# A change to a kernel

A Trainium2 kernel in raw Bass. Each change is traced through the code before it is run; then its result is given, and at the end why.

## The inputs

From the reference program:

~~~python
D_MODEL = 1024
BATCH = 1
SEQ = 256
DEPTH = 2
CHUNK = 64
QBLOCK = 128
HG_HEADS = 4
HG_DK = 128
HG_DV = 128
HG_WIDTH = HG_HEADS * HG_DK
SA_HEADS = 8
SA_DH = 64
SA_WIDTH = SA_HEADS * SA_DH
SA_LATENT = 128
IDX_HEADS = 4
IDX_DIM = 64
TOPK_MAX = 256
SB_HEADS = 8
SB_DH = 64
SB_WIDTH = SB_HEADS * SB_DH
N_BRANCH = 3
BRANCH_WIDTH = 512
D_FF = 2816
N_EXPERTS = 8
TOP_K_EXPERTS = 2
D_FF_EXPERT = 2816
N_DENSE = (DEPTH + 1) // 2
N_MOE = DEPTH // 2
PLE_DIM = 256
EPS = 1e-6
IN_SPLITS = (HG_WIDTH, HG_WIDTH, HG_HEADS * HG_DV, HG_HEADS * HG_DV,
             SA_WIDTH, SA_LATENT, IDX_HEADS * IDX_DIM, IDX_DIM, IDX_HEADS,
             SB_WIDTH, SB_WIDTH, SB_WIDTH, N_BRANCH * D_MODEL)
IN_WIDTH = sum(IN_SPLITS)
kernel_name = "hybrid_hgrn2_dsa_stickbreak_moe_block"
F32 = jnp.float32
_drawn_inputs = setup_inputs
def setup_inputs(seed: int = 0) -> dict:
    key = jax.random.key(seed)
    ks = jax.random.split(key, 24)
    D = D_MODEL
    def nrm(k, shape, fan_in):
        return jax.random.normal(k, shape, F32) * (fan_in ** -0.5)
    def gain(k, shape):
        return 1.0 + 0.02 * jax.random.normal(k, shape, F32)
    return {
        "x": jax.random.normal(ks[0], (BATCH, SEQ, D), F32),
        "p": jax.random.normal(ks[1], (DEPTH, BATCH, SEQ, PLE_DIM), F32),
        "lb_param": 0.1 * jax.random.normal(ks[2], (DEPTH, HG_WIDTH), F32),
        "norm_mix": gain(ks[3], (DEPTH, D)),
        "w_in": nrm(ks[4], (DEPTH, D, IN_WIDTH), D),
        "hg_onorm": gain(ks[5], (DEPTH, HG_DV)),
        "sa_cnorm": gain(ks[6], (DEPTH, SA_LATENT)),
        "sa_wk": nrm(ks[7], (DEPTH, SA_LATENT, SA_DH), SA_LATENT),
        "sa_wv": nrm(ks[8], (DEPTH, SA_LATENT, SA_DH), SA_LATENT),
        "w_branch": nrm(ks[9], (DEPTH, N_BRANCH, BRANCH_WIDTH, D), BRANCH_WIDTH),
        "w_out": nrm(ks[10], (DEPTH, D, D), D),
        "norm_ffn": gain(ks[11], (DEPTH, D)),
        "dense_wg": nrm(ks[12], (N_DENSE, D, D_FF), D),
        "dense_wu": nrm(ks[13], (N_DENSE, D, D_FF), D),
        "dense_wd": nrm(ks[14], (N_DENSE, D_FF, D), D_FF),
        "moe_router": nrm(ks[15], (N_MOE, D, N_EXPERTS), D),
        "moe_wg": nrm(ks[16], (N_MOE, N_EXPERTS, D, D_FF_EXPERT), D),
        "moe_wu": nrm(ks[17], (N_MOE, N_EXPERTS, D, D_FF_EXPERT), D),
        "moe_wd": nrm(ks[18], (N_MOE, N_EXPERTS, D_FF_EXPERT, D), D_FF_EXPERT),
        "norm_ple": gain(ks[19], (DEPTH, D)),
        "ple_gate": nrm(ks[20], (DEPTH, D, D), D),
        "ple_proj": nrm(ks[21], (DEPTH, PLE_DIM, D), PLE_DIM),
        "norm_final": gain(ks[22], (D,)),
    }
def setup_inputs(seed=0):
    import zlib
    import numpy as np
    out = dict(_drawn_inputs(seed))
    spreads = {}
    factors = {'lb_param': 5.36,
     'hg_onorm': 3.237,
     'sa_cnorm': 3.633,
     'norm_ple': 6.096,
     'norm_final': 2.832}
    for name, (base, spread) in spreads.items():
        noise = np.random.default_rng([zlib.crc32(name.encode()), seed]).standard_normal(out[name].shape)
        drawn = base * np.exp(spread * noise) if base else spread * noise
        out[name] = __import__('jax').numpy.asarray(drawn.astype(out[name].dtype))
    for name, factor in factors.items():
        out[name] = (out[name] * factor).astype(out[name].dtype)
    return out
~~~

## The kernel

This version passes the check below. Parts that the changes do not touch are left out, as marked.

~~~python
import concourse.bass as bass
from concourse import mybir
from contextlib import ExitStack
P = 128
SEQ, D = 256, 1024
DEPTH = 2
NT = SEQ // P
KC = D // P
WIDTH = 512
HG_H, SA_H, SB_H, DH, IDX_H = 4, 8, 8, 64, 4
TOPK = 64
FF = 2816
FS = 256
NS = FF // FS
NE = 8
# ... lines 16 to 43 left out
def build(nc, x, p, lb_param, norm_mix, w_in, hg_onorm, sa_cnorm, sa_wk, sa_wv, w_branch, w_out,
          norm_ffn, dense_wg, dense_wu, dense_wd, moe_router, moe_wg, moe_wu, moe_wd, norm_ple,
          ple_gate, ple_proj, norm_final, out):
    f32, f32r, i32, u32, u8 = (mybir.dt.float32, mybir.dt.float32r, mybir.dt.int32, mybir.dt.uint32,
                               mybir.dt.uint8)
    ALU, ACT, AX = mybir.AluOpType, mybir.ActivationFunctionType, mybir.AxisListType
    ctx = ExitStack()
    with ctx:
        def sb(name, cols, dt=f32):
            return ctx.enter_context(nc.sbuf_tensor(name, [P, cols], dt))
        def sem(name):
            return ctx.enter_context(nc.semaphore(name))
        h = sb("h", NT * D)
        whi, wlo = sb("whi", WR * GRAN, f32r), sb("wlo", WR * GRAN, f32r)
        ahi, alo = sb("ahi", 5120, f32r), sb("alo", 5120, f32r)
        ARENA = RAW * GRAN + 18688
        arena = sb("arena", ARENA)
        ident, later, ones = sb("ident", P), sb("later", P), sb("ones", P)
        cnorm, wk2, wv2 = sb("cnorm", P), sb("wk2", P), sb("wv2", P)
        slots_iota = sb("slots_iota", P)
        masks = sb("masks", 8 * P, u8)
        router = sb("router", KC * NE)
        lbp = sb("lbp", 2 * HG_H)
        lb, oml = sb("lb", 2 * HG_H), sb("oml", 2 * HG_H)
        lbt = sb("lbt", 4 * HG_H)
        neg_half = sb("neg_half", 8)
        small = sb("small", 111)
        gains = sb("gains", 6 * KC + DEPTH)
        psel = ahi[:, 4608:4864]
# ... lines 73 to 78 stand in the diff
            return ps[:, b * 512 + off:b * 512 + off + n]
        def raw(slot):
            return arena[:, slot * GRAN:(slot + 1) * GRAN]
        WORK = RAW * GRAN
        ZHG = WORK + 6144
        T = ZHG + 4096
        def wk(off, n):
            return arena[:, off:off + n]
        def zs(i, t, n=512):
            base = WORK + (2 * i + t) * 512 if i < 5 else ZHG + (2 * (i - 5) + t) * 512
            if i >= 9:
                base = WORK + (2 * (i - 9) + t) * 512
            return arena[:, base:base + n]
        def gate(i):
            return arena[:, WORK + 1024 * i:WORK + 1024 * i + 1024]
        gain_row = wk(ZHG, D)
        gain_rows = wk(ZHG, P)
        squares_out = wk(T + 5120, NT * D)
        def u_nat(t):
            return wk(ZHG + 1024 + t * D, D)
# ... lines 99 to 140 left out
        v_nat, v_stored, slots_done, slots_ready = (sem("v_natural"), sem("v_stored"), sem("slots_done"),
                                                    sem("slots_ready"))
# ... lines 143 to 145 left out
                                                      sem("total_done"))
        last_combined, out_scaled = sem("last_combined"), [sem("out_scaled0"), sem("out_scaled1")]
        onehot, ct_done, ct_out = sem("onehot"), sem("combT_done"), sem("combT_out")
# ... lines 149 to 155 stand in the diff
        o_tokens, o_up, o_silu, o_ff, o_tr = (sem("over_tokens"), sem("over_up"), sem("over_silu"), sem("over_ff"),
                                              sem("over_ffT_psum"))
        over_pos = sem("over_pos")
# ... lines 159 to 185 left out
        for j in range(1, NS):
            ORDER += [("up", j, 0), ("up", j, 1), ("down", j - 1, 0)]
        ORDER += [("down", NS - 1, 0)]
        def ff_granule(k, part, wg, wu, down):
            kind, j, q = ORDER[k]
            if kind == "down":
                return wide(down(j))
            return [(part(a, j, q).rearrange("(c p) f -> p c f", p=P), "gu", i) for i, a in enumerate((wg, wu))]
# ... lines 194 to 218 left out
        def h_ready(layer, stage, half):
            return 6 * layer + 2 * ("out", "ffn", "ple").index(stage) + half + 1
        QT, KT, K0, K1, BETA, SCAN = T, T + 1024, T + 2048, T + 3072, T + 4096, T + 7168
        SQT, IQT, IKT, CT, KT2, VD = T, WORK, WORK + 512, T + 1792, T + 2048, T + 2304
        PB, PT0, PT1 = T + 4096, T + 7168, (T, T + 2944)
        ISC, RELU = (WORK + 5120, WORK + 5248), (WORK + 5504, WORK + 1024)
        HQ, HK, HF, HS, HACC, HCROSS, HSG, HGS = (T, T + 1024, T + 2048, T + 3072, T + 4096, T + 5120, T + 5632,
                                                  T + 6656)
        HX = (ZHG, ZHG + 1024)
        PNAT = T + 7936
        SA_PARTS = [(8, 128, 0, 0), (4, 256, 1024, 8), (4, 256, 2048, 12)]
        DSIL, DFF = T, T + 512
# ... lines 231 to 238 left out
        LOGITS, COMB, SEL, POS = T, T + 32, T + 64, T + 96
        TOP, GAP = T + 128, T + 160
        VO, FFTO = T + 3072, T + 4096
        SIL, FFN_, CPN, CSB, Y = T + 256, T + 512, T + 768, T + 1024, T + 1536
# ... lines 243 to 248 stand in the diff
            return ap.rearrange("p (b two m) -> p b two m", two=2, m=m)
        def width_of(n):
# ... lines 251 to 280 left out
        def _(sp):
            def split(n):
                sp.wait_ge(lo_ready, 2 * (n + 1))
            for n in range(M0):
                if n < 2:
                    for t in range(NT):
                        o = t * D + 512 * n
# ... lines 288 to 305 left out
            for m in range(N_MOE):
# ... lines 307 to 310 left out
                def down(j):
# ... lines 312 to 337 left out
        def _(pool):
            count = [0]
            def link(ins):
                count[0] += 1
                ins.then_inc(pool_chain, 1)
                pool.wait_ge(pool_chain, count[0])
# ... lines 344 to 347 left out
            pool.affine_select(out=ident[:, :], in_=ident[:, :], compare_op=ALU.not_equal, fill=1.0,
                               base=0, pattern=[[-1, P]], channel_multiplier=1).then_inc(pool_consts, 1)
            pool.affine_select(out=later[:, :], in_=later[:, :], compare_op=ALU.is_ge, fill=1.0,
                               base=0, pattern=[[-1, P]], channel_multiplier=1).then_inc(pool_consts, 1)
            pool.iota(slots_iota[:, :], [[1, P]], base=0, channel_multiplier=0,
                      allow_small_or_imprecise_dtypes=True).then_inc(pool_consts, 1)
            pool.iota(token_ids[:, :], [[P, NT]], base=0, channel_multiplier=1,
                      allow_small_or_imprecise_dtypes=True).then_inc(token_ids_ready, 1)
            def build_masks():
                pool.wait_ge(pool_consts, 4)
                mf = wk(T, 8 * P)
                link(pool.memset(mf, 0.0))
                link(pool.tensor_copy(mf[:, 0:P], ident[:, :]))
                for i in range(7):
# ... lines 362 to 364 left out
                    link(pool.affine_select(out=v, in_=v, compare_op=ALU.is_ge, fill=0.0, base=0,
                                            pattern=[[-2 * m, P // (2 * m)], [0, m]], channel_multiplier=1))
                    link(pool.affine_select(out=v, in_=v, compare_op=ALU.is_ge, fill=0.0, base=m - 1,
                                            pattern=[[2 * m, P // (2 * m)], [0, m]], channel_multiplier=-1))
                pool.tensor_copy(masks[:, :], mf).then_inc(pool_consts, 1)
            def inverse_root(src, dst, n, over, ready, value, done):
                pool.wait_ge(ready, value)
                link(pool.tensor_scalar(src, src, 1.0 / over, EPS, ALU.mult, ALU.add))
                pool.tensor_tensor(dst, src, neg_half[:, 0:n], ALU.pow).then_inc(done, 1)
            def norm(r):
                inverse_root(ss, rstd(r), 2, D, squares, 2 * (r + 1), rstd_ready)
            def gather_rows():
# ... lines 377 to 380 left out
                for e in range(1, NE):
                    pool.wait_ge(slots_ready, e)
                    pool.wait_ge(gathered, 2 * e)
# ... lines 384 to 389 stand in the diff
                inverse_root(ss, rstd(3 * DEPTH), 2, D, squares, 2 * 3 * DEPTH + 4, rstd_ready)
            def sb_mask(layer, part):
                keep, beta = wk(K0 if part != 1 else K1, 1024), wk(BETA + 1024 * part, 1024)
                for k, (a, fill) in enumerate(((keep, 1.0), (beta, 0.0))):
# ... lines 394 to 396 left out
                    pool.affine_select(out=v, in_=v, compare_op=ALU.is_gt, fill=fill, base=0,
# ... lines 398 to 418 left out
        def _(act):
            def copy(dst, src):
                return nc.scalar.activation(dst, src, ACT.Copy)
            def split_hi(ring, src, w):
                for o, v in zip(halves(whi, ring, w), halves(src, 0, w)):
                    copy(o, v).then_inc(hi_ready, 1)
# ... lines 425 to 444 left out
            def hi_of_transposes(kind, half, r=None):
                for b in range(2):
# ... lines 447 to 449 left out
                    if r is None:
                        copy(ahi[:, o:o + 512], src).then_inc(at_hi, 2)
# ... lines 452 to 473 left out
            def mixer(layer, i):
                if i <= 21 and i != 13 or i >= 31:
                    act.wait_ge(pe_step, layer * N_STEPS + i + 1)
                if i == 0:
                    act.wait_ge(pool_consts, 5)
                    copy(wk(QT, 1024), bank(4, 1024)).then_inc(act_step, 1)
# ... lines 480 to 483 left out
                elif i in (4, 6, 8):
# ... lines 485 to 487 left out
                    copy(wk(dst, 1024), bank(first, 1024)).then_inc(act_step, 1)
                elif i == 5:
                    copy(wk(IQT, 512), bank(4))
                    copy(wk(IKT, 256), bank(5, 256)).then_inc(act_step, 1)
# ... lines 492 to 501 left out
                elif i == 10:
                    copy(ahi[:, 2048:3072], bank(4, 1024)).then_inc(act_step, 1)
                elif i == 11:
                    copy(wk(SQT, 1024), bank(6, 1024)).then_inc(act_step, 1)
                elif i == 12:
                    copy(wk(KT2, 512), bank(6)).then_inc(act_step, 1)
                elif i == 14:
                    exps(layer, 0)
                elif i in (16, 17, 18):
                    copy(wk((PT0, PT1[0], PT1[1])[i - 16], 1024), bank((4, 6, 4)[i - 16], 1024)).then_inc(act_step, 1)
# ... lines 512 to 517 left out
                elif i == 21:
                    nc.scalar.activation(wk(HF, 1024), bank(4, 1024), ACT.Sigmoid).then_inc(hg_sig, 1)
                    nc.scalar.activation(wk(HK, 1024), bank(4, 1024), ACT.Sigmoid, scale=-1.0).then_inc(hg_sig, 1)
                    copy(wk(HQ, 1024), bank(6, 1024)).then_inc(act_step, 1)
# ... lines 522 to 534 left out
            for layer in range(DEPTH):
                base = layer * L1
# ... lines 537 to 548 left out
                for g in range(G_OUT):
                    if g in SLICE_DONE:
                        s = SLICE_DONE[g]
                        act.wait_ge(gemm_done, base + g + 1)
# ... lines 553 to 594 left out
                def hi_of_p():
                    act.wait_ge(pt_ready, layer + 1)
                    copy(ahi[:, PT[layer]:PT[layer] + 512], bank(6 - layer)).then_inc(pt_hi, 1)
# ... lines 598 to 619 left out
                if layer == 0:
                    for k, (kind, j, q) in enumerate(ORDER):
                        if kind == "up" and q == 1:
                            act.wait_ge(gemm_done, base + G_FF + k + 1)
# ... lines 624 to 631 left out
                        if i is not None:
                            act.wait_ge(d_tr, i + 1)
                            o = 2048 + 512 * (i % 2)
                            copy(ahi[:, o:o + 512], bank(turned_bank(i))).then_inc(d_thi, 1)
                        convert(base + G_FF + k + WR)
                else:
                    act.wait_ge(rstd_ready, 5)
                    act.wait_ge(hg_natural, 2)
                    act.wait_ge(gemm_done, base + G_FF)
                    for t in range(NT):
                        nc.scalar.activation(ahi[:, t * D:(t + 1) * D], u_nat(t), ACT.Copy, scale=rstd(4, t)).then_inc(v_hi, 1)
                    act.wait_ge(gap, 1)
                    for i, sign in enumerate((-1.0, 1.0)):
# ... lines 645 to 647 left out
                    convert(base + G_OUT + 3 + WR)
                    def xg_hi_of(q, half, value):
                        act.wait_ge(gathered, value)
                        copy(ahi[:, XG + q * 1024 + half * 512:XG + q * 1024 + half * 512 + 512],
                             bank(6 + half)).then_inc(xg_hi, 1)
                    def comb_out(q, value):
                        act.wait_ge(ct_done, value)
# ... lines 655 to 661 stand in the diff
                            n, s = M0 + e * PER_E + k, e * NS + j
                            if kind == "up" and part == 0 and j > 0:
                                act.wait_ge(m_tr, s)
# ... lines 665 to 670 left out
                                act.wait_ge(gemm_done, n + 1)
                                nc.scalar.activation(wk(SIL, FS), bank(s % 2, FS), ACT.Silu).then_inc(m_silu, 1)
                            if k == PER_E - 2:
# ... lines 674 to 692 stand in the diff
                    with overflow(act):
                        with act.Fori(0, NE * NS) as u:
                            act.wait_ge(o_up, u + 1)
                            nc.scalar.activation(wk(SIL, FS), bank(0, FS), ACT.Silu).then_inc(o_silu, 1)
                first = base + G_PLE0 if layer == 0 else M0 + N_MOE
# ... lines 698 to 711 left out
                else:
                    for half in range(2):
                        if half == 1:
                            gate_of(layer, 1)
                        for t in range(NT):
                            act.wait_ge(h_last, 2 * half + t + 1)
                            nc.scalar.activation(squares_out[:, (2 * half + t) * 512:(2 * half + t + 1) * 512],
                                                 h[:, t * D + half * 512:t * D + half * 512 + 512], ACT.Square,
# ... lines 720 to 724 left out
        def _(dve):
            V = nc.vector
            count = [0]
            def link(ins):
                count[0] += 1
                ins.then_inc(dve_chain, 1)
                dve.wait_ge(dve_chain, count[0])
# ... lines 732 to 757 left out
            def sb_scan(layer, part):
# ... lines 759 to 770 left out
                V.tensor_tensor(b, b, scan[:, :, 1:n + 1], ALU.mult).then_inc(dve_step, 1)
# ... lines 772 to 813 left out
            def hg_build(level):
# ... lines 815 to 817 left out
                V.tensor_tensor(xs[:, :, 1, :], q[:, :, 1, :], f[:, :, 1, :], ALU.mult).then_inc(hg_x, 1)
            def mixer(layer, i):
# ... lines 820 to 894 left out
                elif i < 30:
# ... lines 896 to 911 left out
                    if level == 0:
                        dve.wait_ge(hg_gsig, layer + 1)
                        V.tensor_tensor(wk(ZHG + 3072, 1024), wk(ZHG + 3072, 1024), wk(HGS, 1024), ALU.mult).then_inc(hg_gs, 1)
# ... lines 915 to 917 left out
                elif i == 31:
                    dve.wait_ge(act_step, upto(ACT_STEPS, layer, 31))
                    V.reduce_sum(hss, wk(HSG, 1024).rearrange("p (a v) -> p a v", v=P), AX.X).then_inc(hg_ss, 1)
# ... lines 921 to 924 left out
                    V.tensor_tensor(o, o, hrstd.unsqueeze(2).broadcast_to([P, 8, P]), ALU.mult).then_inc(dve_step, 1)
                elif i == 32:
                    dve.wait_ge(act_step, upto(ACT_STEPS, layer, 32))
                    V.scalar_tensor_tensor(out=alo[:, 4096:5120], in0=bank(4, 1024), scalar=onorm(layer),
                                           in1=ahi[:, 4096:5120].bitcast(f32), op0=ALU.mult, op1=ALU.subtract).then_inc(dve_step, 1)
# ... lines 930 to 934 left out
            def lower_bounds():
# ... lines 936 to 948 left out
                V.tensor_scalar(oml[:, :], lb[:, :], -1.0, 1.0, ALU.mult, ALU.add).then_inc(lb_done, 1)
            for layer in range(DEPTH):
                base = layer * L1
# ... lines 952 to 963 left out
                for g in range(G_OUT):
                    if g in SLICE_DONE and SLICE_DONE[g] < 9 and SLICE_DONE[g] != 5:
                        s = SLICE_DONE[g]
                        dve.wait_ge(gemm_done, base + g + 1)
                        if s == 0:
                            dve.wait_ge(rstd_ready, 3 * layer + 1)
                        V.tensor_scalar(zs(s, 1, SLICES[s][1]), bank(2 * (s % 2) + 1, SLICES[s][1]), rstd(3 * layer, 1), None,
                                        ALU.mult).then_inc(acc_out_dve, 1)
                    if g >= G_BR:
# ... lines 973 to 976 left out
                        dve.wait_ge(gemm_done, base + g + 1)
# ... lines 978 to 981 left out
                        if bi > 0:
                            dve.wait_ge(acc_out_dve, upto(DVE_OUT, layer, A_BR + g - G_BR))
                            m = zs(9 + half, 0, 1024)
                            add = V.tensor_tensor(m, m, gt, ALU.add)
                            if bi == 2:
                                add.then_inc(merged_ready, 1)
# ... lines 988 to 998 left out
                def add_out(half):
                    dve.wait_ge(gemm_done, base + G_OUT + 2 * half + 2)
# ... lines 1001 to 1008 left out
                def times_gain(half):
                    dve.wait_ge(gain_row_landed, 16)
                    dve.wait_ge(h_half, h_ready(1, "out", half))
                    V.tensor_tensor(wk(ZHG + 1024, 2 * D).rearrange("p (t f) -> p t f", t=NT)[:, :, half * 512:half * 512 + 512],
                                    h_half_of(half), gain_row[:, half * 512:half * 512 + 512].unsqueeze(1)
                                    .broadcast_to([P, NT, 512]), ALU.mult).then_inc(hg_natural, 1)
# ... lines 1015 to 1027 left out
                if layer == 0:
# ... lines 1029 to 1032 left out
                    for k, (kind, j, q) in enumerate(ORDER):
                        if kind == "up" and q == 1:
                            for t in range(NT):
                                dve.wait_ge(d_silu, 2 * j + t + 1)
                                V.scalar_tensor_tensor(out=wk(DFF + t * FS, FS), in0=bank(up_bank(j) + t, FS, FS), scalar=rstd(1, t),
                                                       in1=wk(DSIL + t * FS, FS), op0=ALU.mult, op1=ALU.mult).then_inc(d_ff, 1)
# ... lines 1039 to 1041 left out
                        if kind == "down" and j == NS - 1:
                            for half in range(2):
                                if half == 0:
                                    dve.wait_ge(down_half, 1)
                                else:
                                    dve.wait_ge(gemm_done, base + G_PLE0)
# ... lines 1048 to 1050 left out
                else:
# ... lines 1052 to 1060 left out
                    for t in range(NT):
                        link(V.max(wk(TOP + 8 * t, 8), wk(LOGITS + 8 * t, 8)))
                        last = V.max_index(wk(TOP + 16 + 8 * t, 8).bitcast(u32), wk(TOP + 8 * t, 8), wk(LOGITS + 8 * t, 8))
                    link(last)
                    def by_tile(off, n, k):
                        return wk(off, NT * k).rearrange("p (t k) -> p t k", k=k)[:, :, 0:n]
                    V.tensor_tensor(by_tile(GAP, 1, 1), by_tile(TOP, 2, 8)[:, :, 1:2], by_tile(TOP, 2, 8)[:, :, 0:1], ALU.subtract)                        .then_inc(gap, 1)
                    link(V.tensor_copy(by_tile(GAP + 4, 2, 2),
                                       wk(TOP + 16, 16).bitcast(u32).rearrange("p (t k) -> p t k", k=8)[:, :, 0:2]))
                    one, two = by_tile(GAP + 16, 8, 8), by_tile(GAP + 32, 8, 8)
                    for i, o in enumerate((one, two)):
                        last = V.tensor_tensor(o, slots_iota[:, 0:NE].unsqueeze(1).broadcast_to([P, NT, NE]),
                                               by_tile(GAP + 4, 2, 2)[:, :, i:i + 1].broadcast_to([P, NT, NE]), ALU.is_equal)
                    link(last)
                    V.tensor_tensor(by_tile(SEL, 8, 16), one, two, ALU.add).then_inc(sel_ready, 1)
                    dve.wait_ge(gap_exp, 1)
                    for i, o in enumerate((one, two)):
                        w = by_tile(GAP + 10 + 2 * i, 1, 1).broadcast_to([P, NT, NE])
                        last = V.tensor_tensor(o, o, w, ALU.mult)
                    link(last)
                    link(V.tensor_tensor(by_tile(COMB, 8, 16), one, two, ALU.add))
                    for t in range(NT):
                        dve.wait_ge(v_hi, t + 1)
                        V.scalar_tensor_tensor(out=alo[:, t * D:(t + 1) * D], in0=u_nat(t), scalar=rstd(4, t),
                                               in1=ahi[:, t * D:(t + 1) * D].bitcast(f32), op0=ALU.mult, op1=ALU.subtract)                            .then_inc(v_lo, 1)
                    dve.wait_ge(pos_done, 1)
                    link(V.tensor_copy(by_tile(POS, 8, 16), bank(1, 16).rearrange("p (t k) -> p t k", k=8)))
                    def place_tokens(e, done, weighted=False):
                        for t in range(NT):
                            V.tensor_scalar(psel[:, t * P:(t + 1) * P], slots_iota[:, :], col(POS + 16 * t, e),
                                            col(SEL + 16 * t, e), ALU.is_equal, ALU.mult).then_inc(done, 1)
                        for t in range(NT if weighted else 0):
                            V.tensor_scalar(wk(CPN + t * P, P), slots_iota[:, :], col(POS + 16 * t, e),
                                            col(COMB + 16 * t, e), ALU.is_equal, ALU.mult).then_inc(done, 1)
                    def col(first, e):
                        return arena[:, bass.ds(e + first, 1)] if not isinstance(e, int) else wk(first + e, 1)
                    def xg_lo_of(q, half, value):
                        dve.wait_ge(xg_hi, value)
                        o = slice(XG + q * 1024 + half * 512, XG + q * 1024 + half * 512 + 512)
                        lo_of(alo[:, o], bank(6 + half), ahi[:, o]).then_inc(xg_lo, 1)
                    def ffT_lo(s, value):
# ... lines 1102 to 1110 stand in the diff
                    def y_lo(ready, o, n):
                        dve.wait_ge(m_y, ready)
                        lo_of(y_lo_[:, o:o + n], bank(2 + o // 512, n), y_hi[:, o:o + n]).then_inc(m_ylo, 1)
                    place_tokens(0, onehot)
                    convert(base + G_OUT + 3 + WR)
# ... lines 1116 to 1118 left out
                    link(V.reduce_max(wk(GAP + 48, 1), bank(4, 8), AX.X))
                    V.tensor_copy(biggest[:, :], wk(GAP + 48, 1)).then_inc(pos_ready, 1)
                    for e in range(NE):
                        q = e % 2
                        for k, (kind, j, part) in enumerate(ORDER):
# ... lines 1124 to 1131 stand in the diff
                            if k == PER_E - 1 and e == NE - 1:
                                for half in range(2):
                                    y_lo(NE + half, 512 * half, 512)
                            convert(n + WR, (lambda: ffT_lo(s, s + 1)) if k == PER_E - 3 else None)
# ... lines 1136 to 1148 stand in the diff
                                xg_lo_of(1 - q, j - 8, 2 * e + j - 8 + 3)
                    for half in range(2):
                        dve.wait_ge(last_combined, half + 1)
                        for t in range(NT):
# ... lines 1153 to 1159 stand in the diff
                        last.then_inc(over_pos, 1)
                        dve.wait_ge(over_pos, 1)
                        with dve.Fori(0, NE) as e:
                            place_tokens(e, o_onehot, weighted=True)
                            V.memset(wk(Y, 1024), 0.0)
# ... lines 1165 to 1168 left out
                            with dve.Fori(0, NS) as j:
                                dve.wait_ge(o_silu, e * NS + j + 1)
                                V.tensor_tensor(wk(FFN_, FS), wk(SIL, FS), bank(0, FS, FS), ALU.mult).then_inc(o_ff, 1)
# ... lines 1172 to 1174 left out
                                V.tensor_tensor(wk(Y, 1024), wk(Y, 1024), bank(2, 1024), ALU.add).then_inc(o_y, 1)
                                dve.wait_ge(o_y, e * NS + j + 1)
                            for t in range(NT):
                                dve.wait_ge(o_combined, e * 2 + t + 1)
                                add_to_h(h[:, t * D:(t + 1) * D], bank(6, 1024)).then_inc(o_added, 1)
                            dve.wait_ge(o_added, e * 2 + 2)
                    V.memset(wk(GAP, 1), 0.0).then_inc(h_half, 2)
                first = base + G_PLE0 if layer == 0 else M0 + N_MOE
# ... lines 1183 to 1187 left out
                def gated(half, t=None):
# ... lines 1189 to 1191 left out
                    link(V.tensor_tensor(wk(T + o, n), wk(T + o, n), bank(PROJ[half] + (t or 0), n), ALU.mult))
                    if t is None:
                        return add_to_h(h_half_of(half), wk(T + o, n).rearrange("p (t f) -> p t f", t=NT))
                    return add_to_h(h[:, t * D + half * 512:t * D + half * 512 + 512], wk(T + o, n))
# ... lines 1196 to 1202 left out
                else:
                    convert(first + 2 + WR)
                    for half in range(2):
# ... lines 1206 to 1209 left out
                        for t in range(NT):
                            o = slice(half * 512, half * 512 + 512)
                            V.tensor_tensor(u_nat(t)[:, o], h[:, t * D + half * 512:t * D + half * 512 + 512], gain_row[:, o],
                                            ALU.mult).then_inc(u_ready, 1)
                    dve.wait_ge(u_ready, 4)
            dve.wait_ge(rstd_ready, 3 * DEPTH + 1)
            V.tensor_scalar(u_nat(0), u_nat(0), rstd(3 * DEPTH, 0), None, ALU.mult).then_inc(out_scaled[0], 1)
        @block.tensor
        def _(pe):
# ... lines 1219 to 1303 left out
            def mixer(layer, i):
# ... lines 1305 to 1343 left out
                elif i == 10:
# ... lines 1345 to 1347 left out
                    for pair in range(SB_H // 2):
                        two = []
# ... lines 1350 to 1457 left out
            for layer in range(DEPTH):
                base = layer * L1
# ... lines 1460 to 1544 left out
                else:
# ... lines 1546 to 1569 left out
                    def gather(half, ready, onehot_value, done):
                        pe.wait_ge(ready, onehot_value)
                        for c in range(4):
                            for t in range(NT):
                                o = bank(6 + half, P, c * P)
                                vc = t * D + (4 * half + c) * P
# ... lines 1576 to 1578 left out
                    def tokens_of_slots():
# ... lines 1580 to 1582 left out
                        last.then_inc(slots_done, 1)
                    def turn_rows(half):
                        for c in range(4):
                            last = TE.transpose(bank(6 + half, P, c * P), wk(XN + (4 * half + c) * P, P), ident[:, :])
                        last.then_inc(gathered, 1)
                    pe.wait_ge(token_ids_ready, 1)
                    def comb_transposed(done=ct_done, begun=None):
                        for t in range(NT):
                            src = psel[:, t * P:(t + 1) * P].bitcast(f32) if begun is None else wk(CPN + t * P, P)
                            last = TE.transpose(bank(5, P, t * P), src, ident[:, :])
                            if t == 0 and begun is not None:
                                last.then_inc(begun, 1)
                        last.then_inc(done, 1)
                    def combine_half(q, t, half, o):
# ... lines 1597 to 1606 stand in the diff
                                             start=True, stop=True)
                        last.then_inc(done, 1)
                    def transpose_ff(s):
                        for c in range(2):
                            last = TE.transpose(bank(4, P, c * P), wk(FFN_ + c * P, P), ident[:, :])
                        last.then_inc(m_tr, 1)
# ... lines 1613 to 1619 stand in the diff
                            n, s = M0 + e * PER_E + k, e * NS + j
                            if kind == "up":
                                if k < 2:
                                    pe.wait_ge(xg_hi, 2 * e + k + 1)
                                    pe.wait_ge(xg_lo, 2 * e + k + 1)
# ... lines 1625 to 1633 left out
                                pe.wait_ge(m_ff, s + 2)
                                transpose_ff(s + 1)
                            pe.wait_ge(m_thi, s + 1)
# ... lines 1637 to 1643 stand in the diff
                                        .then_inc(done, 1)
# ... lines 1645 to 1676 stand in the diff
                    with overflow(pe):
                        with pe.Fori(0, NE) as e:
                            pe.wait_ge(o_onehot, e * 4 + 4)
                            comb_transposed(o_ct, o_used)
# ... lines 1681 to 1687 left out
                            with pe.Fori(0, NS) as j:
# ... lines 1689 to 1707 left out
                                for half in range(2):
                                    for c in range(2):
                                        last = TE.matmul(bank(2 + half), wk(FFTO + c * P, P),
                                                         over[:, c * D + half * 512:c * D + half * 512 + 512],
# ... lines 1712 to 1752 left out
~~~

## The check

Each version is built for the chip and then run in the instruction-level simulator with its race detector on. The run must end, and the outputs must be finite and agree with the reference within bounds. A version can fail by a data race, a semaphore race, a deadlock, NaN or inf, wrong values, a read of memory that it has not written, or a refusal by the build. The simulator fills memory that was never written with NaN and refuses most reads of bytes that still belong to an earlier tile.

## Change 1, to the kernel above

~~~diff
--- before.py
+++ after.py
@@ -73,6 +73,8 @@
         biggest = sb("biggest", 1, i32)
         token_of = sb("token_of_slot", NE, u32)
         token_ids = sb("token_ids", NT)
+        row_of = sb("row_of_token", 2 * NT, u32)
+        y_dram = nc.dram_tensor("y_rows", ((NE - 1) * P, D), f32).ap()
         v_dram = nc.dram_tensor("v_rows", (SEQ, D), f32).ap()
         ps = ctx.enter_context(nc.psum_tensor("ps", [P, 8 * 512], f32))
         def bank(b, n=512, off=0):
@@ -149,7 +151,9 @@
         gathered, xg_hi, xg_lo = sem("gathered"), sem("xg_hi"), sem("xg_lo")
         m_silu, m_ff, m_tr, m_thi, m_tlo = (sem("moe_silu"), sem("moe_ff"), sem("moe_ffT"),
                                             sem("moe_ffT_hi"), sem("moe_ffT_lo"))
-        m_y, m_ylo, combined, comb_added = sem("moe_y"), sem("moe_y_lo"), sem("combined"), sem("comb_added")
+        m_y, m_ylo, comb_added = sem("moe_y"), sem("moe_y_lo"), sem("comb_added")
+        y_stored, rows_ready, rows_landed, rows_added = (sem("y_stored"), sem("rows_ready"), sem("rows_landed"),
+                                                         sem("rows_added"))
         stored = sem("stored")
         o_landed, o_used, o_onehot, o_gathered, o_ct = (sem("over_landed"), sem("over_used"), sem("over_onehot"),
                                                         sem("over_gathered"), sem("over_combT"))
@@ -243,6 +247,8 @@
         y_hi, y_lo_, place_t = ahi[:, 0:D], alo[:, 0:D], ahi[:, D:D + 512]
         VT = T + 3072
         XN = T + 4096
+        ROWS = (XN, T + 3072)
+        KEPT, BASE, PICK, SHARE = T + 128, T + 144, T, T + 224
         XG, FFT = 2048, 4096
         PT = (4096, XG)
         def blocks(ap, m):
@@ -384,6 +390,17 @@
                     pool.indirect_dma_start(out=wk(XN, D), out_offset=None, in_=v_dram[:, :],
                                             in_offset=bass.IndirectOffsetOnAxis(ap=token_of[:, e:e + 1], axis=0))\
                         .then_inc(tokens_landed, 16)
+                    pool.wait_ge(m_y, e)
+                    pool.dma_start(y_dram[(e - 1) * P:e * P, :], wk(Y, D)).then_inc(y_stored, 16)
+                pool.wait_ge(y_stored, 16 * (NE - 1))
+                pool.wait_ge(rows_ready, 1)
+                pool.wait_ge(gathered, 2 * NE)
+                for i in range(2 * NT):
+                    if i >= 2:
+                        pool.wait_ge(rows_added, i - 1)
+                    pool.indirect_dma_start(out=wk(ROWS[i % 2], D), out_offset=None, in_=y_dram[:, :],
+                                            in_offset=bass.IndirectOffsetOnAxis(ap=row_of[:, i:i + 1], axis=0))\
+                        .then_inc(rows_landed, 16)
             def last_norm():
                 pool.wait_ge(squares, 2 * 3 * DEPTH + 4)
                 link(pool.tensor_tensor(ss, last_ss[:, 0:2], last_ss[:, 2:4], ALU.add))
@@ -655,7 +672,6 @@
                         copy(place_t[:, q * 256:q * 256 + 256], bank(5, 256)).then_inc(ct_out, 1)
                     for half in range(2):
                         xg_hi_of(0, half, half + 1)
-                    comb_out(0, 1)
                     for e in range(NE):
                         q = e % 2
                         for k, (kind, j, part) in enumerate(ORDER):
@@ -674,19 +690,20 @@
                                 act.wait_ge(m_tr, s + 2)
                                 ffT_hi(s + 1)
                             if k == PER_E - 1:
-                                act.wait_ge(combined, 2 * e)
                                 if e < NE - 1:
+                                    if e > 0:
+                                        act.wait_ge(y_stored, 16 * e)
                                     act.wait_ge(gemm_done, n + 1)
-                                    copy(y_hi, bank(2, 1024)).then_inc(m_y, 1)
+                                    copy(wk(Y, 1024), bank(2, 1024)).then_inc(m_y, 1)
                                 else:
                                     for half in range(2):
                                         act.wait_ge(*((down_half, 2) if half == 0 else (gemm_done, n + 1)))
                                         copy(y_hi[:, half * 512:half * 512 + 512], bank(2 + half)).then_inc(m_y, 1)
                             convert(n + WR)
                             if kind == "down" and j == 6:
-                                if e + 1 < NE:
-                                    comb_out(1 - q, e + 2)
-                                else:
+                                if e + 1 == NE - 1:
+                                    comb_out(1 - q, 1)
+                                elif e == NE - 1:
                                     hi_of_p()
                             if kind == "down" and j in (8, 9) and e + 1 < NE:
                                 xg_hi_of(1 - q, j - 8, 2 * e + j - 8 + 3)
@@ -1102,9 +1119,27 @@
                         dve.wait_ge(m_thi, value)
                         o = slice(FFT + 256 * (s % 2), FFT + 256 * (s % 2) + 256)
                         lo_of(alo[:, o], bank(4, 256), ahi[:, o]).then_inc(m_tlo, 1)
-                    def add_combined(e, t):
-                        dve.wait_ge(combined, 2 * e + t + 1)
-                        return add_weighted(e, t, h[:, t * D:(t + 1) * D], bank(6, 1024)).then_inc(comb_added, 1)
+                    def rows_of_tokens():
+                        kept, base, pick = by_tile(KEPT, 8, 8), by_tile(BASE, 8, 8), by_tile(PICK, 8, 8)
+                        V.tensor_scalar(kept, by_tile(POS, 8, 16), float(P), None, ALU.is_lt)
+                        link(V.tensor_scalar(base, by_tile(POS, 8, 16), float(P - 1), None, ALU.min))
+                        link(V.memset(kept[:, :, NE - 1:NE], 0.0))
+                        link(V.scalar_tensor_tensor(out=base, in0=slots_iota[:, 0:NE].unsqueeze(1).broadcast_to([P, NT, NE]),
+                                                    scalar=float(P), in1=base, op0=ALU.mult, op1=ALU.add))
+                        for i, o in enumerate((one, two)):
+                            link(V.tensor_tensor(o, o, kept, ALU.mult))
+                            link(V.reduce_sum(wk(SHARE + 2 * i, 2), o, AX.X))
+                            link(V.tensor_scalar(pick, o, 0.0, None, ALU.is_gt))
+                            link(V.tensor_tensor(pick, pick, base, ALU.mult))
+                            link(V.reduce_sum(wk(SHARE + 4 + 2 * i, 2), pick, AX.X))
+                        V.tensor_copy(row_of[:, :], wk(SHARE + 4, 2 * NT)).then_inc(rows_ready, 1)
+                    def add_rows(i):
+                        t = i % 2
+                        dve.wait_ge(rows_landed, 16 * (i + 1))
+                        view = h[:, t * D:(t + 1) * D]
+                        V.scalar_tensor_tensor(out=view, in0=wk(ROWS[i % 2], D), scalar=wk(SHARE + i, 1), in1=view,
+                                               op0=ALU.mult, op1=ALU.add).then_inc(rows_added, 1)
+                        dve.wait_ge(rows_added, i + 1)
                     def add_weighted(e, t, view, psum_view):
                         return V.scalar_tensor_tensor(out=view, in0=psum_view, scalar=col(COMB + 16 * t, e), in1=view,
                                                       op0=ALU.mult, op1=ALU.add)
@@ -1124,8 +1159,6 @@
                             n, s = M0 + e * PER_E + k, e * NS + j
                             if kind == "up" and part == 0 and j > 0:
                                 ffT_lo(s - 1, s)
-                            if k == 1 and e > 0:
-                                y_lo(e, 0, 1024)
                             if kind == "up" and part == 1:
                                 dve.wait_ge(m_silu, s + 1)
                                 V.tensor_tensor(wk(FFN_, FS), wk(SIL, FS), bank(s % 2, FS, FS), ALU.mult).then_inc(m_ff, 1)
@@ -1136,13 +1169,16 @@
                             if kind == "down" and j == 1 and e + 1 < NE:
                                 if e == 0:
                                     dve.wait_ge(gathered, 2)
-                                dve.wait_ge(ct_done, e + 1)
+                                else:
+                                    dve.wait_ge(slots_done, e)
                                 place_tokens(e + 1, onehot)
+                            if kind == "down" and j == 2 and e == 0:
+                                rows_of_tokens()
                             if kind == "down" and j == 3 and e + 1 < NE:
                                 dve.wait_ge(slots_done, e + 1)
                                 V.tensor_copy(token_of[:, e + 1:e + 2], bank(5, 1, SEQ)).then_inc(slots_ready, 1)
-                            if kind == "down" and j in (2, 4) and e > 0:
-                                add_combined(e - 1, (j - 2) // 2)
+                            if kind == "down" and j in (2, 4, 5, 7) and e == NE - 1:
+                                add_rows((2, 4, 5, 7).index(j))
                             if kind == "down" and j == 6 and e == NE - 1:
                                 lo_of_p()
                             if kind == "down" and j in (8, 9) and e + 1 < NE:
@@ -1153,7 +1189,7 @@
                             last = add_weighted(NE - 1, t, h[:, t * D + half * 512:t * D + half * 512 + 512],
                                                 bank((6 if half == 0 else 0) + t))
                         last.then_inc(comb_added, 1)
-                    dve.wait_ge(comb_added, 2 * NE)
+                    dve.wait_ge(comb_added, 2)
                     with overflow(dve):
                         for t in range(NT):
                             last = V.tensor_scalar(wk(POS + 16 * t, NE), wk(POS + 16 * t, NE), -float(P), None, ALU.add)
@@ -1597,10 +1633,6 @@
                         place, f = place_t[:, q * 256 + t * P:q * 256 + t * P + P], slice(half * 512, half * 512 + 512)
                         TE.matmul(o, place, y_hi[:, f], start=True, stop=False)
                         return TE.matmul(o, place, y_lo_[:, f], start=False, stop=True)
-                    def combine(q, t):
-                        for half in range(2):
-                            last = combine_half(q, t, half, bank(6 + half))
-                        last.then_inc(combined, 1)
                     def combine_over(q, t, done):
                         for half in range(2):
                             last = TE.matmul(bank(6 + half), wk(CSB + q * 256 + t * P, P), wk(Y + half * 512, 512),
@@ -1613,7 +1645,6 @@
                     pe.wait_ge(v_lo, NT)
                     for half in range(2):
                         gather(half, onehot, 2, gathered)
-                    comb_transposed()
                     for e in range(NE):
                         q = e % 2
                         for k, (kind, j, part) in enumerate(ORDER):
@@ -1637,7 +1668,6 @@
                             pe.wait_ge(m_tlo, s + 1)
                             if j == 0 and e > 0:
                                 pe.wait_ge(m_y, e)
-                                pe.wait_ge(m_ylo, e)
                             if k == PER_E - 1 and e == NE - 1:
                                 for half, done in ((0, down_half), (1, gemm_done)):
                                     by_half(n, n % WR, FFT + 256 * (s % 2), half, [bank(2 + half)], False, True, P)\
@@ -1645,32 +1675,27 @@
                             else:
                                 wide_granule(n, n % WR, FFT + 256 * (s % 2), [(bank(2), bank(3))],
                                              P, j == 0, j == NS - 1, last_slice if j == NS - 2 else None)
-                            if j in (2, 4) and e > 0:
-                                t = (j - 2) // 2
-                                if t == 1:
-                                    pe.wait_ge(comb_added, 2 * (e - 1) + 1)
-                                pe.wait_ge(xg_lo, 2 * e + 2)
-                                combine(1 - q, t)
                             if j == 2 and e + 1 < NE:
                                 pe.wait_ge(onehot, 2 * e + 4)
-                                pe.wait_ge(ct_out, e + 1)
+                                if e > 0:
+                                    pe.wait_ge(slots_ready, e)
                                 tokens_of_slots()
                             if j == 6:
-                                if e + 1 < NE:
+                                if e + 1 == NE - 1:
                                     pe.wait_ge(slots_ready, e + 1)
                                     comb_transposed()
-                                else:
-                                    pe.wait_ge(ct_out, NE)
+                                elif e == NE - 1:
+                                    pe.wait_ge(ct_out, 1)
                                     turn_p()
                             if j in (8, 9) and e + 1 < NE:
                                 if j == 8:
-                                    pe.wait_ge(comb_added, 2 * e)
+                                    pe.wait_ge(xg_lo, 2 * e + 2)
                                 pe.wait_ge(tokens_landed, 16 * (e + 1))
                                 turn_rows(j - 8)
-                    pe.wait_ge(comb_added, 2 * NE - 2)
+                    pe.wait_ge(xg_lo, 2 * NE)
                     for half in range(2):
                         pe.wait_ge(m_y, NE + half)
-                        pe.wait_ge(m_ylo, NE + half)
+                        pe.wait_ge(m_ylo, half + 1)
                         for t in range(NT):
                             last = combine_half(q, t, half, bank((6 if half == 0 else 0) + t))
                         last.then_inc(last_combined, 1)
~~~

### Trace

1. Hunks in order.
- Allocation: `row_of` [P,4] u32, DRAM `y_dram` of 896 rows by 1024.
- Semaphores: `combined` goes; `y_stored`, `rows_ready`, `rows_landed`, `rows_added` come.
- Offsets: `ROWS = (XN, T+3072)`, `KEPT`, `BASE`, `PICK`, `SHARE`.
- Pool `gather_rows`: stores Y for experts 0..6, then four indirect gathers.
- ACT: initial `comb_out` goes; Y receives banks 2 and 3; one `comb_out` at e=6.
- DVE: `rows_of_tokens` and `add_rows` replace `add_combined`; `y_lo` for e>0 goes; `place_tokens` waits change; `comb_added` target becomes 2.
- PE: per-expert `combine` goes; waits around banks 5, 6, 7 and the final combine change.

2. New SBUF regions, relative to T.
- PICK is 0..16 (old LOGITS), COMB 32..64, SEL 64..96, POS 96..128.
- KEPT 128..144 and BASE 144..160 cover TOP and its indices. `one` is 176..192, `two` 192..208, the count maximum 208, SHARE 224..232, and SIL starts at 256.
- LOGITS and TOP are last read on DVE before `link`s, so their reuse is in order.
- ROWS span 3072..5120, Y is 1536..2560, and `squares_out` starts at 5120. No printed live region collides.
- `row_of` adds 16 bytes per partition to SBUF.

3. Values in `rows_of_tokens` at e=0, j=2.
- `one` and `two` already carry their weights, and COMB was summed from them before, so multiplying them by `kept` harms nothing.
- `base` = 128*expert + min(pos,127), at most 895 for expert 6.
- Expert 7 has `kept` 0, so its share and row are both 0. An overflowed token also gets share 0 and row 0.
- Every index therefore lies inside 896 rows.
- SHARE columns are 2*choice + t; `add_rows(i)` takes t=i%2 and SHARE+i, which agrees.
- The first `kept` operation is unlinked, but the next operation is linked before `kept` is touched again. The ScalarE/VectorE queues are strict FIFO by the Trainium skill's PSUM page, and a linked completion separates the two. The other dependent operations are linked. The conversion of exact integers to u32 is legal.

4. Y storage.
- ACT at e=0 waits for `gemm_done`, copies banks 2 and 3 to Y, and increments `m_y` to 1. Pool iteration e=1 passes `pool.wait_ge(m_y, e)` and stores rows 0..127.
- At e=3, ACT waits `y_stored` at 48, the stores of experts 0, 1 and 2, before overwriting Y. At e=6 it waits 96.
- Pool's last store is issued after `m_y` 7. Only one store is in flight, so each multiple of 16 on `y_stored` has one meaning.
- `pool.wait_ge(y_stored, 16 * (NE - 1))` waits 112 before any gather. All 896 DRAM rows are written before the read.

5. Could Pool's `m_y` wait deadlock? Token gather e is issued before that wait, and PE turns its rows at j=8 and 9 of expert e-1. `m_y` e comes after that. The next iteration needs `slots_ready` e+1, given at j=3 of expert e, which does not need Pool. No cycle.

6. Bank 5 and psel.
- `place_tokens(e+1)` for e>0 waits `slots_done` e, so PE has finished reading the former psel. At e=0 `gathered` 2 covers the gather's reads.
- `tokens_of_slots` for e>0 waits `slots_ready` e, closing DVE's read of bank 5.
- At e=6 the transpose waits `slots_ready` 7, and psel holds expert 7 from onehot 16. ACT waits `ct_done` 1 and writes the q=1 half of `place_t`, which the final combine reads with q=1. `turn_p` waits `ct_out` 1. Closed.

7. Banks 2, 3, 6, 7.
- Removing `m_ylo` at j=0 leaves ACT as the only reader of banks 2 and 3, covered by `m_y` e.
- `turn_rows` waits `xg_lo` 2e+2: initially 2, then two per expert, so it means both readers of banks 6 and 7 have finished. The final wait of 16 equals 2+7*2.
- `m_y` reaches 7, then 8 and 9, matching NE+half. `m_ylo` now counts 1 and 2, matching `half + 1`. `comb_added` counts 2.
- Lines that might hold other users of `comb_added` are left out.

8. Row gathers. `gathered` 16 equals 2 initial plus 14, so XN has been read by PE before row gather 0 overwrites it.
- i=0 goes to XN and i=1 to T+3072, issued with no wait between them because of `if i >= 2`.
- i=2 waits `rows_added` 1 and i=3 waits 2, so buffer reuse is guarded if each DVE wait is sound.

9. Is each DVE wait sound? `dve.wait_ge(rows_landed, 16 * (i + 1))` with i=0 needs 16.
- Gathers 0 and 1 are both in flight, and both use `.then_inc(rows_landed, 16)`.
- The Trainium skill's DMA page says each Pool DMA's 16 increments come from engines that finish independently. It warns that two DMAs in flight on one semaphore let such a wait pass before the earlier one has landed.
- Example: 10 increments of gather 0 plus 6 of gather 1 give 16 while 6 engines of gather 0 are still writing XN.
- Being on one Pool queue does not order them: the same page states that nothing orders DMAs across the 16 engines.

10. Does another line close step 9? The waits before the gathers are on `y_stored`, `rows_ready` and `gathered`; none concerns gather 0's completion. `rows_added` is incremented only after the doubtful wait. For i=1 the wait is 32, and gather 2 can already be in flight, so 32 can likewise be met by increments of gathers 1 and 2. Only i=3's 64 needs everything. The contrast with `tokens_landed` is plain: there each next gather waits on `gathered`, which follows PE's wait, so one DMA is in flight. The suspicion stands.

11. Final adds to h. `add_rows` waits on its own `rows_added`, so the second choice reads a finished sum, and the last half-row adds come later on DVE. Overflow reuse of Y follows `rows_landed` 64, which implies Pool's wait for the stores. No further fault.

12. Weighing. Indices, shares, banks and the remaining counters agree, so wrong values, deadlock and unwritten reads are unlikely. The one unclosed point is `rows_landed` at 16 and 32, where increments of two unordered gathers can meet one wait. The structure exists on every run, though a detector that keeps one Pool queue in order would let it through. The forecast is a semaphore race at DVE's first wait for gathered rows, with considerable doubt.

Verdict before the run: it fails with a semaphore race (chance of passing: 45 in 100).

### Result

The version failed with a semaphore race.

~~~text
SemaphoreRace: DVE (I-6694) waits for semaphore $207 rows_landed >= 16, which can be met by Pool (I-1489) (incremented it to 16) and also by Pool (I-1492) (incremented it to 32): on hardware the wait may pass after either.
~~~

## Trying a fix

Step 9 found this fault: Pool's I-1489 and I-1492 are row gathers 0 and 1, raising `rows_landed` to 16 and 32, and DVE's I-6694 is the first wait in `add_rows`. Gather i must follow the full landing of gather i-1, which also closes step 10's wait for 32.

~~~diff
--- before.py
+++ after.py
@@ -399,4 +399,6 @@
                     if i >= 2:
                         pool.wait_ge(rows_added, i - 1)
+                    if i > 0:
+                        pool.wait_ge(rows_landed, 16 * i)
                     pool.indirect_dma_start(out=wk(ROWS[i % 2], D), out_offset=None, in_=y_dram[:, :],
                                             in_offset=bass.IndirectOffsetOnAxis(ap=row_of[:, i:i + 1], axis=0))\
~~~

Each gather is now issued only after all increments of the earlier ones, so 16, 32, 48 and 64 each have one meaning. DVE's wait for 16 is safe because gather 1's increments come after those it counts. Both row buffers stay in use, no semaphore is added, and Pool waits only for transfers already issued, so no cycle arises. The remaining risk is a second fault hidden in left-out users of `Y`, `T + 3072` or bank 5. Chance of passing: 83 in 100.

The patched version passed the check.

The run confirms that the patched version passes, but not that it behaves so on a chip, where it was not run. The patch closes the race with more order than needed: the cause's "Gather i must follow the full landing of gather i-1" is too strong, because a semaphore per buffer would also do. It gives up the overlap of two gathers in flight; a gather can still land during an add.

## Why change 1 failed

The rule that decides is stated by the Trainium skill's DMA page: a DMA runs on engines that finish independently, so two DMAs in flight on one semaphore can fill a count together. Before the change there were no row gathers: DVE added the combined rows from banks 6 and 7, behind PE's `combined`.

A chip would be exposed too: DVE could read part of XN before gather 0 lands, and the DMA page reports such stale reads on trn2. This kernel itself was not run there.

The trace in hindsight. The forecast was right, for the right cause. Steps 8 to 10 decided it, and they hold. Step 5 holds on the printed lines of the Pool loop; the lines before that loop are left out. The result settles the doubt in step 12 whether one Pool queue would be taken as order: the checker does not take it so for these two gathers' increments of `rows_landed`. The wait for 32 in step 10 is open in the same way by the code, and so is the wait for 48, which step 12 leaves out when it calls 16 and 32 the one unclosed point, since gather 3 waits only for `rows_added` 2; the run of the failing version names only the first wait. Step 7 left open whether left-out lines hold other users of `comb_added`, and the pass of the patched version shows no fault there.

To carry over. When a change issues several DMAs that raise one semaphore, check whether two can be in flight together: a wait for the first one's count needs either a semaphore for each DMA in flight, with each reuse of it held behind the wait for its earlier DMA, or each DMA held until the earlier one has fully landed.
